# Decoder layer with four mixing branches and routed experts

A Trainium2 kernel in raw Bass, and a series of changes to it. Each change is traced through the code, then its result is given.

The kernel runs one decoder layer on 256 tokens: an adaptive normalisation, mixing branches (pooling, spatial gating, convolution, attention), a gated merge, and a feed-forward part with routed experts. Weights stream through a ring of `SLOTS` buffers filled by the sync engine, and each engine runs its own instruction stream, ordered only by named semaphores. In the opening phase the tensor engine transposes the normalised `x` into PSUM banks 4 to 7 with `turn_x`. For each quarter of the features, the vector engine forms shift and scale columns, and the scalar and vector engines each write one chunk of `hT` from the turned `x`. The tensor engine waits on `h_done` before it multiplies a quarter's chunks by the input weights in banks 0 to 3.

## The inputs

The reference program's inputs, by name, type and shape:

~~~text
x: float32 [1, 256, 1024]
c: float32 [1, 1024]
w_in: float32 [1, 1024, 6148]
b_f: float32 [1, 4]
pool_w: float32 [1, 4, 64, 64]
pool_scale: float32 [1, 256]
sg_ln_g: float32 [1, 256]
sg_ln_b: float32 [1, 256]
sg_w: float32 [1, 4, 128, 128]
sg_b: float32 [1, 4, 128]
conv_w: float32 [1, 31, 256]
conv_b: float32 [1, 256]
conv_ln_g: float32 [1, 256]
conv_ln_b: float32 [1, 256]
w_branch: float32 [1, 4, 256, 1024]
w_out: float32 [1, 1024, 1024]
mix_norm_g: float32 [1, 1024]
ffn_norm_g: float32 [1, 1024]
ada_w: float32 [1, 1024, 6144]
ada_b: float32 [1, 6144]
router_w: float32 [1, 1024, 64]
router_bias: float32 [1, 64]
exp_w1: float32 [1, 64, 1024, 256]
exp_w3: float32 [1, 64, 1024, 256]
exp_w2: float32 [1, 64, 256, 1024]
shared_w1: float32 [1, 1024, 256]
shared_w3: float32 [1, 1024, 256]
shared_w2: float32 [1, 256, 1024]
final_norm_g: float32 [1024]
~~~

## The kernel

This version passes the check below. Parts that the changes do not touch are left out, as marked.

~~~python
from contextlib import ExitStack
import concourse.bass as bass
from concourse import mybir
F32 = mybir.dt.float32
I32 = mybir.dt.int32
F32R = mybir.dt.float32r
ALU = mybir.AluOpType
ACT = mybir.ActivationFunctionType
AX = mybir.AxisListType.X
P = 128
D = 1024
T = 256
TB = T // P
KD = D // P
BW = 256
NB = 4
HEADS = 4
HD = BW // HEADS
TAPS = 31
E = 64
TOPK = 6
GROUPS = 8
TOPG = 4
ROUTE_SCALE = 2.5
FF = 256
CAP = 32
PAIRS = E // 2
MAX_PASS = P // CAP
EPS = 1e-6
NEG = -1e30
COL = {"pool": 0, "sg_u": 256, "sg_v": 512, "conv_a": 768, "conv_g": 1024, "q": 1280, "k": 1536,
       "v": 1792, "f": 2048, "gate": 2052}
RING_PAIRS = 2
SLOTS = 6 * RING_PAIRS
STEPS = PAIRS // RING_PAIRS
GROUP = 4
BODY_PAIRS = 2 * GROUP
BODIES = PAIRS // BODY_PAIRS
BODY_STEPS = BODY_PAIRS // RING_PAIRS
SPLIT = BODIES // 2
SPARE_PAIR = BODY_PAIRS - 1
SPAN = GROUP * P
UNIT = 2048
LOW, HIGH = slice(0, UNIT // 2), slice(UNIT // 2, UNIT)
MIX = ["conv_g", "conv_a", "q", "k", "v", "sg_v", "sg_u", "pool"]
CONV_AT = 4
LAG = 3
FIRST_READS = 6
AHEAD = 2
N_GATE = 16
N_EARLY = 8
QUARTERS = 4
QK = KD // QUARTERS
QUARTER_AT = 768
QUARTER_W = 1024
QUARTER_COLS = [256, 0, 512, 768]
ADA_AT = [0, 2, 1, 3, 4, 5, 8, 9, 6, 7, 10, 11]
CONV_FIRST = 15
# ... lines 59 to 69 left out
UNITS = unit_plan()
SHIFT = -len(UNITS) % SLOTS
SLOT = {u: (i + SHIFT) % SLOTS for i, u in enumerate(UNITS)}
LAST = {SLOT[u]: u for u in UNITS}
BEFORE = {u: UNITS[i - SLOTS] for i, u in enumerate(UNITS) if i >= SLOTS}
FILLS = {u: i // SLOTS for i, u in enumerate(UNITS)}
CONST = {"ident": 128, "upper": 128, "strict": 128, "ones": 256,
         "fold": 64, "fold_f": HEADS, "inv": 512, "iota": CAP, "thr": 3, "mask": 384}
C_AT, C_W = {}, 0
# ... lines 79 to 81 left out
C_EARLY = C_AT["upper"]
PARAM = {"c": 8, "mix_g": 8, "shift_b": 8, "scale_b": 8, "pool_scale": 2, "conv_b": 2, "conv_g": 2, "conv_beta": 2,
         "conv_w": 2 * TAPS, "b_f": 1}
P_AT, P_W = {}, 0
# ... lines 86 to 88 left out
MISC = {"wf": KD * 32, "sg_w": HEADS * P, "pool_w": 2 * P, "sg_g": BW, "sg_beta": BW, "sg_bias": 2 * T}
M_AT, M_W = {}, 0
# ... lines 91 to 93 left out
OUT_BANK = [6, 7, 4, 5]
def decoder_layer(nc, a, out):
    with ExitStack() as ctx:
        def sb(name, shape, dt=F32):
            return ctx.enter_context(nc.sbuf_tensor(name, shape, dt))
        def sem(name):
            return ctx.enter_context(nc.semaphore(name))
# ... lines 101 to 136 left out
        def mi(name, pattern, **kw):
            return misc[:, M_AT[name]:M_AT[name] + MISC[name]].rearrange(pattern, **kw)
# ... lines 139 to 144 left out
        PAD = TAPS - 1
        PP = 16
        KA = HD + 2
# ... lines 148 to 160 left out
        with ExitStack() as mixing:
            def early(name, shape):
                return mixing.enter_context(nc.sbuf_tensor(name, shape, F32))
# ... lines 164 to 210 left out
        def gathered_at(parity, m, k):
            return xg[:, k // 2, k % 2 * GROUP + m, :] if parity else xg[:, m, k % 2 * GROUP + k // 2, :]
        def gathered_row(parity, k):
            return xg[:, k // 2, k % 2 * GROUP:(k % 2 + 1) * GROUP, :] if parity else xg[:, :, k % 2 * GROUP + k // 2, :]
# ... lines 215 to 223 left out
        top = cm(TB, GROUPS, 8)
        gs, gt_g, eq_g, pre_g = (cm(TB, GROUPS) for _ in range(4))
        hidT_s = x_sb[:, 0, 0:4 * P].rearrange("p (b j t) -> p b j t", b=TB, j=2)
        spare_half = [gate_m, flat2]
        spare_w1 = scale_f.rearrange("p (k f) -> p k f", f=FF)
        ch = carver(shift_f, D)
        sg1, th, hid = ch(FF), ch(FF), ch(FF)
        bank = [ctx.enter_context(nc.psum_tensor(f"bank{i}", [P, 512], F32)) for i in range(8)]
        B_UNIT = [0, 1]
        B_COLS = [3, 4, 4, 4]
        B_CAST = [3, 3, 3, 3, 3, 3, 3, 2]
        B_OUT = [0, 1, 2, 3]
        B_GATH, B_HID, B_Y = 4, 5, [6, 7]
        B_FIRST = [6, 3]
        B_SCORE = [0, 1]
        B_SHARED = [7, 4]
        landed = [sem(f"landed{s}") for s in range(SLOTS)]
        w13_landed = [sem(f"w13_landed{r}") for r in range(RING_PAIRS)]
        w13_low = [sem(f"w13_low{r}") for r in range(RING_PAIRS)]
# ... lines 243 to 247 left out
        names = """x_in const_in par_in misc_in late_in bias_in v_step a_step p_step
            final_in c_sig c_rep x_sq x_var x_rstd xn_done xT_done ada_done ada_read col_done early_step early_done quarter_done acc_step ac_done h_done
            unit_done f_half f_tiled f_done f_read exp_f cum_done cum_rows  conv_done
            q_done k_done tv_done sigv_done v_var v_rstd vn_done tu_done sigu_done
            sgw_done sg_done sg_y pooled_done pool_mm pool_y zero_done
            csum_done conv_c cvar_done conv_var conv_rstd conv_n conv_sig conv_y
            logits_done logit_done exp_done prob_done pT_done pT_read av_done av_y
            gb_done merged_done branch_done acc_done cast_done cast_read out_mm
            x2_done x2_sq x2_var x2_rstd h2_done h2T_done h2T_read
# ... lines 257 to 259 left out
        S = {n: sem(n) for n in names}
        unit_read = [sem(f"unit_read{b}") for b in range(2)]
        def cn(name, lo=0, hi=None):
            at = C_AT[name]
            return const[:, at + lo:at + (CONST[name] if hi is None else hi)]
        def pr(name, lo=0, hi=None):
            at = P_AT[name]
            return par[:, at + lo:at + (PARAM[name] if hi is None else hi)]
        ident = cn("ident")
        def unit_bank(i):
            return i if i < 4 else B_UNIT[i % 2]
        def turned_x(k):
            return bank[4 + 2 * (k // 4) + k % 2][:, k // 2 % 2 * T:(k // 2 % 2 + 1) * T]
        def unit(u):
            return ring[:, SLOT[u], :]
        def linker(eng, s):
            count = [0]
            def link(ins):
                count[0] += 1
                ins.then_inc(s, 1)
                eng.wait_ge(s, count[0])
            return link
        def source(u):
            kind, i = u
            if kind == "ada" and i < N_EARLY:
                c = (i % 2) * D + (i // 2) * 256
                return a["ada_w"][0, :, c:c + 256].rearrange("(k p) n -> p k n", p=P)
            if kind == "quarter":
                return a["w_in"][0, i * QK * P:(i + 1) * QK * P, QUARTER_AT:QUARTER_AT + QUARTER_W].rearrange("(k p) n -> p k n", p=P)
            if kind == "ada":
                c = ADA_AT[i // 2] * 512
                return a["ada_w"][0, (i % 2) * 512:(i % 2 + 1) * 512, c:c + 512].rearrange("(k p) n -> p k n", p=P)
# ... lines 292 to 299 left out
        def used_up(u):
            kind, i = u
            return {"ada": (S["ada_done"], i + 1) if i < 2 else (S["early_done"], i - 1) if i < N_EARLY else (S["acc_done"], i - N_EARLY + 1),
                    "quarter": (S["quarter_done"], i + 1) if i < QUARTERS - 1 else (S["unit_done"], 4), "mix": (S["unit_done"], i + 1), "gate": (S["unit_done"], 9 + i),
                    "branch": (S["branch_done"], 4 * i + 4), "out": (S["out_mm"], 4), "sw1": (S["sh_done"], TB),
                    "sw3": (S["sh_done"], TB)}[kind]
# ... lines 306 to 309 left out
        def _(sp):
            sp.dma_start(x_sb[:, :, :], a["x"][0].rearrange("(b p) d -> p b d", p=P)).then_inc(S["x_in"], 16)
            for u in UNITS:
# ... lines 313 to 316 left out
                if len(src.shape) == 3:
                    dst = dst.rearrange("p (k n) -> p k n", k=src.shape[1])
                sp.dma_start(dst, src).then_inc(landed[SLOT[u]], 16)
            def load_13(r, e, w, it, cols=slice(0, UNIT)):
                sp.dma_start(ring[:, 6 * r + 2 * e + w, cols],
                             w13_src[w][bass.ds(it * (2 * RING_PAIRS) + (2 * r + e), 1), :, cols].rearrange("e p n -> (e p) n"))\
                  .then_inc(w13_low[r] if cols == LOW else w13_landed[r], 16)
            def load_2(r, e, it):
                sp.dma_start(ring[:, 6 * r + 4 + e, :],
                             w2_src[bass.ds(it * (2 * RING_PAIRS) + (2 * r + e), 1)].rearrange("e p n -> (e p) n"))\
                  .then_inc(w2_landed[r], 16)
# ... lines 328 to 342 left out
            def load_body(body, of):
                for j in range(BODY_STEPS):
                    for r in range(RING_PAIRS):
                        load_pair(r, body * BODY_STEPS + j, of * BODY_STEPS + j, 2 * j + r == BODY_PAIRS - 1)
            def load_spare_half(j):
                sp.wait_ge(*[(S["picked_done"], TB), (S["pair_gates"], 1)][j])
                sp.dma_start(spare_half[j], w2_src[2 * SPARE_PAIR][:, j * D:(j + 1) * D]).then_inc(spare_landed, 16)
            for r in range(RING_PAIRS):
# ... lines 351 to 354 left out
                if r:
                    sp.wait_ge(S["acc_done"], N_GATE)
                    sp.wait_ge(S["x2_done"], 4)
                    sp.wait_ge(S["x2_sq"], 4)
# ... lines 359 to 385 left out
        def _(pool):
# ... lines 387 to 389 left out
            def fill(t, value, count):
                pool.memset(t, value).then_inc(S["zero_done"], 1)
                pool.wait_ge(S["zero_done"], count)
            fill(zp[:, :, 0:PP], 0.0, 1)
            pool.wait_ge(S["early_done"], N_EARLY - 2)
            pool.dma_start(misc, a["misc"]).then_inc(S["misc_in"], 16)
            pool.dma_start(const[:, C_EARLY:], a["const"][:, C_EARLY:]).then_inc(S["misc_in"], 16)
# ... lines 397 to 400 left out
            fill(w8s[:, 0:PP], 0.0, 4)
            pool.wait_ge(S["xT_done"], 2 * KD)
            fill(qa[HD:KA, :, :], 1.0, 5)
            fill(ka[HD:KA, :, :], 1.0, 6)
# ... lines 405 to 407 left out
            pool.wait_ge(S["pT_done"], HEADS)
            pool.wait_ge(S["av_done"], 1)
            for dst, v in ((gate_m, 2), (scale_b, 4), (shift_f, 3), (gate_f, 5)):
                pool.dma_start(dst, a["ada_bp"][0:1, v * D:(v + 1) * D].partition_broadcast(P)).then_inc(S["bias_in"], 16)
            pool.dma_start(scale_f, a["ffn_norm_g"][0:1, :].partition_broadcast(P)).then_inc(S["bias_in"], 16)
# ... lines 413 to 416 left out
        def _(act):
# ... lines 418 to 420 left out
            act.wait_ge(S["par_in"], 16)
            act.activation(csig[:, :], pr("c"), ACT.Sigmoid).then_inc(S["c_sig"], 1)
            act.wait_ge(S["x_in"], 16)
            for tb in range(TB):
                link(act.activation(junk[:, :], x_sb[:, tb, :], ACT.Square, accum_out=ssq[:, tb:tb + 1]))
            act.activation(ssq[:, 2:4], ssq[:, 0:2], ACT.Copy, scale=1.0 / D).then_inc(S["x_sq"], 1)
            act.wait_ge(S["x_var"], 1)
            act.activation(rstd[:, 2:4], rstd[:, 0:2], ACT.Sqrt).then_inc(S["x_rstd"], 1)
            act.wait_ge(S["ada_done"], 2)
            act.activation(part[:, 0, :], bank[B_COLS[0]][:, :], ACT.Copy).then_inc(S["ada_read"], 1)
            for q in range(QUARTERS):
                k = QK * q + 1
                act.wait_ge(S["xT_done"], 4 * QK * (q // 2 + 1))
                act.wait_ge(S["ac_done"], 2 * (q + 1))
                act.activation(hT[:, k, :], turned_x(k), ACT.Identity,
                               bias=s_c[:, k:k + 1], scale=a_c[:, k:k + 1]).then_inc(S["h_done"], 1)
            def read_unit(i):
                act.wait_ge(S["unit_done"], i + 1)
            def ub(i):
                return bank[unit_bank(i)]
            read_unit(0)
            act.activation(sig_c[:, :, :].rearrange("p j t -> p (j t)"), ub(0)[:, :], ACT.Sigmoid).then_inc(unit_read[0], 1)
            read_unit(2)
            act.wait_ge(S["f_half"], 1)
            act.activation(f_tiles[:, :], bank[7][:, 0:T], ACT.Copy).then_inc(S["f_tiled"], 1)
            act.wait_ge(S["zero_done"], 6)
            for h in range(HEADS):
                lo = 64 * (h % 2)
                ins = act.activation(qa[0:HD, h, :], ub(2)[lo:lo + HD, (h // 2) * T:(h // 2 + 1) * T], ACT.Copy,
                                     scale=HD ** -0.5)
                ins.then_inc(unit_read[0] if h == HEADS - 1 else S["q_done"], 1)
            act.wait_ge(S["f_read"], 2)
            link(act.activation(fz[:, 2, :], fz[:, 1, :], ACT.Exp, scale=-1.0))
            act.activation(fz[:, 1, :], fz[:, 2, :], ACT.Ln, bias=1.0).then_inc(S["exp_f"], 1)
            read_unit(3)
            act.wait_ge(unit_read[1], 1)
            for h in range(HEADS):
                lo = 64 * (h % 2)
                ins = act.activation(ka[0:HD, h, :], ub(3)[lo:lo + HD, (h // 2) * T:(h // 2 + 1) * T], ACT.Copy)
                ins.then_inc(unit_read[1] if h == HEADS - 1 else S["k_done"], 1)
            act.wait_ge(S["cum_done"], 2)
            act.dma_start(qa[HD:HD + 1, :, :], fz[:, 0:1, :]).then_inc(S["cum_rows"], 16)
            act.dma_start(ka[HD + 1:HD + 2, :, :], fz[:, 1:2, :]).then_inc(S["cum_rows"], 16)
            read_unit(4)
            act.activation(v_sb[:, :, :].rearrange("p b c -> p (b c)"), ub(4)[:, :], ACT.Copy)\
               .then_inc(unit_read[0], 1)
            def exps(h):
                act.wait_ge(S["logit_done"], 3 * (h + 1))
                for qb in range(2):
                    lo, n = (0, P) if qb == 0 else (P, T)
                    act.activation(prob[:, h, lo:lo + n], logit[:, h % 2, lo:lo + n], ACT.Exp,
                                   bias=nmax[:, h, qb:qb + 1], accum_out=psum_p[:, h, qb:qb + 1])\
                       .then_inc(S["exp_done"], 1)
            def probs_turned(h):
                act.wait_ge(S["pT_done"], h + 1)
                act.activation(probT[:, h, :], bank[4 + h][:, 0:384], ACT.Copy).then_inc(S["pT_read"], 1)
            read_unit(5)
            act.activation(zv[:, :, :].rearrange("p b c -> p (b c)"), ub(5)[:, :], ACT.Copy)\
               .then_inc(unit_read[1], 1)
            exps(0)
            exps(1)
            exps(2)
            exps(3)
            read_unit(6)
            act.activation(zu[:, :, :].rearrange("p b c -> p (b c)"), ub(6)[:, :], ACT.Copy)\
               .then_inc(unit_read[0], 1)
            probs_turned(0)
            probs_turned(1)
            read_unit(7)
            act.activation(zp[:, :, PP:PP + T], ub(7)[:, :].rearrange("p (j t) -> p j t", j=2), ACT.Copy)\
               .then_inc(unit_read[1], 1)
            act.wait_ge(S["tv_done"], 1)
            act.activation(tv[:, :, :], tv[:, :, :], ACT.Sigmoid).then_inc(S["sigv_done"], 1)
            act.wait_ge(S["tu_done"], 1)
            act.activation(tu[:, :, :], tu[:, :, :], ACT.Sigmoid).then_inc(S["sigu_done"], 1)
            probs_turned(2)
            probs_turned(3)
            act.wait_ge(S["v_var"], 1)
            act.activation(rstd[:, 14:16], rstd[:, 12:14], ACT.Sqrt).then_inc(S["v_rstd"], 1)
            def gate_read(g):
                read_unit(8 + g)
                if g >= LAG + 2:
                    act.wait_ge(S["gb_done"], g - LAG - 1)
                act.activation(sig[:, g % (LAG + 2), :], ub(8 + g)[:, :], ACT.Sigmoid).then_inc(unit_read[g % 2], 1)
            gate_read(0)
            act.wait_ge(S["av_done"], 1)
            act.activation(y[:, 3, :, :].rearrange("p j t -> p (j t)"), bank[4][:, :], ACT.Copy).then_inc(S["av_y"], 1)
            for g in range(N_GATE):
                if g:
                    gate_read(g)
                if g == CONV_AT:
                    act.wait_ge(S["conv_var"], 1)
                    act.activation(mean_c[:, :], rs_c[:, :], ACT.Sqrt).then_inc(S["conv_rstd"], 1)
                    act.wait_ge(S["conv_n"], 2)
                    act.activation(sq_c[:, :, :], conv[:, :, :], ACT.Sigmoid).then_inc(S["conv_sig"], 1)
            def square_2(k):
                cols = slice((k % 2) * 512, (k % 2 + 1) * 512)
                act.wait_ge(S["x2_done"], k + 1)
                act.activation(sig[:, k % 2, :], x_sb[:, k // 2, cols], ACT.Square, scale=1.0 / 32, accum_out=ssq[:, 4 + k:5 + k])\
                   .then_inc(S["x2_sq"], 1)
            def root_2(tb):
                act.wait_ge(S["x2_var"], tb + 1)
                act.activation(rstd[:, 6 + tb:7 + tb], rstd[:, 4 + tb:5 + tb], ACT.Sqrt).then_inc(S["x2_rstd"], 1)
            def h2_turned(tb):
                for q in range(2):
                    act.wait_ge(S["h2T_done"], 2 * tb + q + 1)
                    act.activation(hT[:, 4 * q:4 * q + 4, tb * P:(tb + 1) * P],
                                   bank[OUT_BANK[2 * tb + q]][:, :].rearrange("p (k t) -> p k t", k=4), ACT.Copy)\
                       .then_inc(S["h2T_read"], 1)
            def leading(tb):
                act.activation(h_part[0][:, tb, :, :], h2[:, tb, :].rearrange("p (q k) -> p k q", k=KD), ACT.Copy)\
                   .then_inc(S["part_done"], 1)
            def score_halves(tb):
                act.wait_ge(S["sc_half"], tb + 1)
                act.activation(sc_T[:, tb, 0:P], bank[B_SCORE[tb]][:, 0:P], ACT.Copy).then_inc(S["sc_read"], 1)
            def scores(tb):
                act.wait_ge(S["sc_mm"], tb + 1)
                act.activation(score[:, tb, :], bank[B_SCORE[tb]][:, P:P + E], ACT.Sigmoid).then_inc(S["score_done"], 1)
            square_2(0)
            square_2(1)
# ... lines 541 to 552 left out
            def shared_sigmoid(tb):
                act.wait_ge(S["sh_done"], tb + 1)
                act.activation(hid_s[:, tb, :], bank[B_SHARED[tb]][:, 0:FF], ACT.Sigmoid).then_inc(S["sh_sig"], 1)
            shared_sigmoid(0)
            shared_sigmoid(1)
# ... lines 558 to 561 left out
            def body(use):
                for m in range(BODY_PAIRS):
                    n = use * BODY_PAIRS + m
                    r, step = m % 2, use * (BODY_PAIRS // 2) + m // 2
                    def copy_gathered(q):
                        act.wait_ge(S["gathered"], 2 * n + (KD + 1 + q))
                        act.activation(gathered_row(1 - m // GROUP, 2 * (m % GROUP) + q),
                                       bank[B_GATH][:, :].rearrange("p (m s) -> p m s", m=GROUP), ACT.Copy)\
                           .then_inc(S["gath_read"], 1)
                    act.wait_ge(w13_used[r], step + 1)
                    act.activation(sg1[:, :], bank[B_HID][:, 0:FF], ACT.Sigmoid).then_inc(S["sig1_done"], 1)
                    act.wait_ge(S["slot_gated"], 4 * n + 4)
                    act.activation(give[:, r, :], bank[B_Y[0]][:, 0:P], ACT.Copy)\
# ... lines 575 to 580 left out
                    act.wait_ge(S["y_gated"], 2 * n + 1)
                    act.activation(y_part[0][:, 0:512], bank[B_Y[0]][:, :], ACT.Copy).then_inc(S["y_top"], 1)
                    act.wait_ge(S["y_gated"], 2 * n + 2)
                    act.activation(y_part[0][:, 512:D], bank[B_Y[1]][:, :], ACT.Copy).then_inc(S["y_top"], 1)
            with act.Fori(0, SPLIT) as use:
                body(use)
# ... lines 587 to 602 left out
            act.wait_ge(S["x3_rstd"], 2)
            act.activation(h2[:, 0, 512:D], bank[B_OUT[1]][:, :], ACT.Copy, scale=rstd[:, 10:11]).then_inc(S["last_scaled"], 1)
        @block.vector
        def _(dve):
            link = linker(dve, S["v_step"])
            dve.wait_ge(S["c_sig"], 1)
            link(dve.tensor_tensor(cact[:, :], csig[:, :], pr("c"), ALU.mult))
            dve.tensor_copy(crep[:, :, :], cact[:, :].unsqueeze(2).to_broadcast([P, KD, 32])).then_inc(S["c_rep"], 1)
            dve.wait_ge(S["x_sq"], 1)
            link(dve.tensor_scalar(rstd[:, 0:2], ssq[:, 2:4], EPS, None, ALU.add))
            dve.reciprocal(rstd[:, 0:2], rstd[:, 0:2]).then_inc(S["x_var"], 1)
            dve.wait_ge(S["x_rstd"], 1)
            for tb in range(TB):
                dve.tensor_scalar(xn[:, tb, :], x_sb[:, tb, :], rstd[:, 2 + tb:3 + tb], None, ALU.mult)\
                   .then_inc(S["xn_done"], 1)
            def early(i):
                u = ("ada", i)
                q, half = i // 2, i % 2
                w = unit(u).rearrange("p (k n) -> p k n", k=KD)
                acc = part[:, q, half * 256:half * 256 + 256]
                dve.wait_ge(landed[SLOT[u]], 16 * (FILLS[u] + 1))
                for k in range(KD):
                    if k:
                        dve.wait_ge(S["early_step"], KD * (i - 2) + k)
                        ins = dve.scalar_tensor_tensor(out=acc, in0=w[:, k, :], scalar=cact[:, k:k + 1], in1=acc, op0=ALU.mult, op1=ALU.add)
                    else:
                        ins = dve.tensor_scalar(acc, w[:, k, :], cact[:, k:k + 1], None, ALU.mult)
                    ins.then_inc(S["early_step"], 1)
                dve.wait_ge(S["early_step"], KD * (i - 1))
                dve.sem_inc(S["early_done"], 1)
            def shift_and_scale(q):
                at = slice(QK * q, QK * (q + 1))
                dve.wait_ge(S["col_done"], q + 1)
                if q == 0:
                    link(dve.tensor_reduce(ada_c[:, q, :], bank[B_COLS[0]][:, :].rearrange("p (c q r) -> p c q r", c=4, q=4)[:, :, :, 0],
                                           AX, ALU.add))
                    sums = ada_c[:, q, :]
                else:
                    sums = bank[B_COLS[q]][:, 0:4]
                dve.tensor_tensor(s_c[:, at], sums[:, 0:2], pr("shift_b")[:, at], ALU.add).then_inc(S["ac_done"], 1)
                link(dve.tensor_tensor(ada_c[:, q, 2:4], sums[:, 2:4], pr("scale_b")[:, at], ALU.add))
                dve.scalar_tensor_tensor(out=a_c[:, at], in0=ada_c[:, q, 2:4], scalar=1.0, in1=pr("mix_g")[:, at],
                                         op0=ALU.add, op1=ALU.mult).then_inc(S["ac_done"], 1)
                dve.wait_ge(S["ac_done"], 2 * (q + 1))
                dve.wait_ge(S["xT_done"], 4 * QK * (q // 2 + 1))
                k = QK * q
                dve.tensor_scalar(hT[:, k, :], turned_x(k), a_c[:, k:k + 1], s_c[:, k:k + 1], ALU.mult, ALU.add)\
                   .then_inc(S["h_done"], 1)
            shift_and_scale(0)
            for q in range(1, QUARTERS):
                early(2 * q)
                early(2 * q + 1)
                shift_and_scale(q)
            dve.wait_ge(S["misc_in"], 32)
            for h in range(HEADS):
                dve.tensor_tensor(sgw[:, h, :], sgw[:, h, :], cn("upper"), ALU.mult).then_inc(S["sgw_done"], 1)
            dve.wait_ge(S["unit_done"], 2)
            dve.wait_ge(unit_read[0], 1)
            dve.wait_ge(S["p_step"], 1)
            dve.tensor_tensor(glu[:, :, PAD:PAD + T], bank[1][:, :].rearrange("p (j t) -> p j t", j=2),
                              sig_c[:, :, :], ALU.mult).then_inc(unit_read[1], 1)
            dve.wait_ge(S["f_done"], 1)
            dve.tensor_scalar(fz[:, 0, :], bank[7][0:HEADS, T:2 * T], par[0:HEADS, P_AT["b_f"]:P_AT["b_f"] + 1], None,
                              ALU.add).then_inc(S["f_read"], 1)
            dve.wait_ge(S["f_read"], 1)
# ... lines 668 to 674 left out
            dve.wait_ge(S["cum_done"], 1)
            dve.tensor_scalar(fz[:, 1, :], fz[:, 0, :], -1.0, None, ALU.mult).then_inc(S["cum_done"], 1)
            dve.wait_ge(unit_read[1], 1)
            def conv_taps(first, last):
                for i in range(first, last):
                    for j in range(2):
                        w = pr("conv_w", j * TAPS + i, j * TAPS + i + 1)
                        src = glu[:, j, i:i + T]
                        if i:
# ... lines 684 to 689 left out
            def accumulate(i):
# ... lines 691 to 693 left out
                acc = part2[:, m % 2, :]
                dve.wait_ge(landed[SLOT[u]], 16 * (FILLS[u] + 1))
                if half == 0 and m >= 2:
                    dve.wait_ge(S["cast_done"], m - 1)
# ... lines 698 to 719 left out
            def normalise(h):
                dve.wait_ge(S["exp_done"], 2 * (h + 1))
                link(dve.reciprocal(rden[:, h, :], psum_p[:, h, :]))
                for qb in range(2):
                    lo, n = (0, P) if qb == 0 else (P, T)
                    dve.tensor_scalar(prob[:, h, lo:lo + n], prob[:, h, lo:lo + n], rden[:, h, qb:qb + 1], None, ALU.mult)\
                       .then_inc(S["prob_done"], 1)
# ... lines 727 to 734 left out
            def gelu_inner(t, z):
                link(dve.tensor_tensor(t, z, z, ALU.mult))
                link(dve.tensor_scalar(t, t, 1.5957691216057308 * 0.044715, 1.5957691216057308, ALU.mult, ALU.add))
                return dve.tensor_tensor(t, t, z, ALU.mult)
            dve.wait_ge(unit_read[1], 3)
            gelu_inner(tv[:, :, :], zv[:, :, :]).then_inc(S["tv_done"], 1)
            dve.wait_ge(unit_read[0], 4)
            gelu_inner(tu[:, :, :], zu[:, :, :]).then_inc(S["tu_done"], 1)
            conv_taps(CONV_FIRST, CONV_FIRST + 4)
# ... lines 744 to 749 left out
            dve.reciprocal(rstd[:, 12:14], rstd[:, 12:14]).then_inc(S["v_var"], 1)
            dve.wait_ge(unit_read[1], 4)
            dve.wait_ge(S["zero_done"], 6)
            link(dve.tensor_tensor(w2s[:, :, 1:], zp[:, :, 1:], zp[:, :, 0:PP + T - 1], ALU.add))
# ... lines 754 to 778 left out
            def conv_norm_1():
                dve.wait_ge(S["csum_done"], 1)
                link(dve.tensor_scalar(mean_c[:, :], bank[7][:, 0:T], 1.0 / BW, None, ALU.mult))
                for j in range(2):
                    link(dve.tensor_tensor(conv[:, j, :], conv[:, j, :], mean_c[:, :], ALU.subtract))
                dve.tensor_tensor(sq_c[:, :, :], conv[:, :, :], conv[:, :, :], ALU.mult).then_inc(S["conv_c"], 1)
            def conv_norm_2():
                dve.wait_ge(S["cvar_done"], 1)
                link(dve.tensor_scalar(rs_c[:, :], bank[6][:, 0:T], 1.0 / BW, EPS, ALU.mult, ALU.add))
                dve.reciprocal(rs_c[:, :], rs_c[:, :]).then_inc(S["conv_var"], 1)
            def merge(g):
                dc, n = g // 4, g % 4
                dve.wait_ge(unit_read[g % 2], g // 2 + 5)
                dve.wait_ge(S["branch_done"], g + 1)
                dst = merged[:, 2 * dc:2 * dc + 2, :].rearrange("p k t -> p (k t)")
                o = dst if n == 0 else gb[:, :]
                if n and 3 * dc + n > 1:
                    dve.wait_ge(S["merged_done"], 3 * dc + n - 1)
                dve.tensor_tensor(o, bank[4 + g % 2][:, :], sig[:, g % (LAG + 2), :], ALU.mult).then_inc(S["gb_done"], 1)
                if n:
                    dve.wait_ge(S["gb_done"], g + 1)
# ... lines 800 to 850 left out
            def trailing(tb):
                dve.wait_ge(S["part_done"], tb + 1)
                dve.tensor_tensor(h_part[1][:, tb, :, :], h2[:, tb, :].rearrange("p (q k) -> p k q", k=KD),
                                  h_part[0][:, tb, :, :], ALU.subtract).then_inc(S["rest_done"], 1)
# ... lines 855 to 898 left out
            def passes_needed():
                link(dve.tensor_reduce(most[:, 2:3], most[:, 0:2], AX, ALU.max))
                link(dve.tensor_tensor(over[:, :], most[:, 2:3].to_broadcast([P, 3]), cn("thr"), ALU.is_gt))
                link(dve.tensor_reduce(most[:, 2:3], over[:, :], AX, ALU.add))
                dve.tensor_scalar(n_pass[:, :], most[:, 2:3], 1.0, None, ALU.add).then_inc(S["npass_done"], 1)
            def build(m, first, before):
                sl = slice(first, first + 2) if isinstance(first, int) else bass.ds(first, 2)
# ... lines 906 to 910 left out
                dve.wait_ge(S["take_built"], before * 2 + 2)
                dve.tensor_scalar(pos[:, :, sl], pos[:, :, sl], -float(CAP), None, ALU.add).then_inc(S["pos_next"], 1)
            def pair_gates(r, first):
                sl = slice(first, first + 2) if isinstance(first, int) else bass.ds(first, 2)
                dve.tensor_copy(turner[:, r, P:P + 8].rearrange("p (t i e) -> p t i e", t=TB, i=2), gate_parts[:, :, :, sl])\
                   .then_inc(S["pair_gates"], 1)
            def shared_product(tb):
                dve.wait_ge(S["sh_sig"], tb + 1)
                link(dve.tensor_tensor(hid_s[:, tb, :], hid_s[:, tb, :], bank[B_SHARED[tb]][:, 0:FF], ALU.mult))
                dve.tensor_tensor(hid_s[:, tb, :], hid_s[:, tb, :], bank[B_SHARED[tb]][:, FF:2 * FF], ALU.mult)\
                   .then_inc(S["sh_hid"], 1)
# ... lines 922 to 1000 left out
            link(dve.scalar_tensor_tensor(out=rstd[:, 9:10], in0=mv[:, 0, 0:1], scalar=mv[:, 0, 0:1], in1=mv[:, 0, 1:2],
                                          op0=ALU.mult, op1=ALU.add))
            link(dve.tensor_scalar(rstd[:, 9:10], rstd[:, 9:10], EPS, None, ALU.add))
            dve.reciprocal(rstd[:, 9:10], rstd[:, 9:10]).then_inc(S["x3_var"], 1)
            dve.wait_ge(S["x3_sq"], 2)
            link(dve.tensor_scalar(rstd[:, 8:9], ssq[:, 0:1], ssq[:, 1:2], EPS, ALU.add, ALU.add))
            dve.reciprocal(rstd[:, 8:9], rstd[:, 8:9]).then_inc(S["x3_var"], 1)
            for tb in (1, 0):
                dve.wait_ge(S["x3_rstd"], 2 - tb)
                for hf in range(1 + tb):
                    cols = slice(hf * 512, (hf + 1) * 512)
                    dve.scalar_tensor_tensor(out=h2[:, tb, cols], in0=bank[B_OUT[2 * tb + hf]][:, :], scalar=rstd[:, 10 + tb:11 + tb],
                                             in1=final_g[:, cols], op0=ALU.mult, op1=ALU.mult).then_inc(S["fin_done"], 1)
        @block.tensor
        def _(pe):
            def mm(o, lhsT, rhs, start=True, stop=True):
                return pe.matmul(o, lhsT, rhs, start=start, stop=stop, skip_group_check=True)
            def ready(u):
                pe.wait_ge(landed[SLOT[u]], 16 * (FILLS[u] + 1))
            def ada(i):
                u = ("ada", i)
                ready(u)
                w = unit(u).rearrange("p (k n) -> p k n", k=KD)
                for k in range(KD):
                    ins = mm(bank[B_COLS[0]][32 * (k % 4):32 * (k % 4) + 32, 256 * i:256 * i + 256], crep[:, k, :], w[:, k, :],
                             k < 4, k >= 4)
                ins.then_inc(S["ada_done"], 1)
            def turn_x(q):
                for tb in range(TB):
                    pe.wait_ge(S["xn_done"], tb + 1)
                    for k in range(QK * q, QK * (q + 1)):
                        pe.transpose(turned_x(k)[:, tb * P:(tb + 1) * P], xn[:, tb, k * P:(k + 1) * P], ident).then_inc(S["xT_done"], 1)
            def columns():
                pe.wait_ge(S["ada_read"], 1)
                for c in range(4):
                    ins = pe.transpose(bank[B_COLS[0]][:, c * P:(c + 1) * P], part[:, 0, c * P:(c + 1) * P], ident)
                ins.then_inc(S["col_done"], 1)
            def column_sums(q):
                pe.wait_ge(S["early_done"], 2 * q)
                for c in range(4):
                    ins = mm(bank[B_COLS[q]][:, c:c + 1], part[:, q, c * P:(c + 1) * P], one_c[:, :])
                ins.then_inc(S["col_done"], 1)
            def keep_busy(count):
                for i in range(count):
                    mm(bank[0][0:32, 0:256], crep[:, 0, :], crep[:, :, :].rearrange("p k n -> p (k n)"))
            def quarter(q, i):
                w = unit(("quarter", q)).rearrange("p (k n) -> p k n", k=QK)
                for m in range(2):
                    for k in range(QK):
                        at = QUARTER_COLS[i] + m * P
                        ins = mm(bank[unit_bank(i)][:, m * T:(m + 1) * T], w[:, k, at:at + P], hT[:, QK * q + k, :],
                                 q == 0 and m == 0 and k == 0, q == QUARTERS - 1 and k == QK - 1)
                if q == QUARTERS - 1:
                    ins.then_inc(S["unit_done"], 1)
                return ins
            pe.wait_ge(S["c_rep"], 1)
            keep_busy(5)
            ada(0)
            ada(1)
            pe.wait_ge(S["const_in"], 16)
            turn_x(0)
            turn_x(1)
            columns()
            pe.wait_ge(S["p_step"], 2)
            for q in range(QUARTERS):
                pe.wait_ge(S["h_done"], QK * (q + 1))
                ready(("quarter", q))
                for i in range(3):
                    quarter(q, i)
                if q == 0:
                    turn_x(2)
                    turn_x(3)
                if q + 1 < QUARTERS:
                    column_sums(q + 1)
                if q + 1 < QUARTERS:
                    quarter(q, 3).then_inc(S["quarter_done"], 1)
                else:
                    quarter(q, 3)
            def begin_unit(i, u):
                ready(u)
                pe.wait_ge(unit_read[i % 2], 1 if i == 4 else i // 2)
                return bank[unit_bank(i)], unit(u).rearrange("p (k n) -> p k n", k=KD)
            def forget_sum():
                pe.wait_ge(S["f_tiled"], 1)
                mm(bank[7][0:HEADS, T:2 * T], cn("fold_f"), f_tiles[:, :]).then_inc(S["f_done"], 1)
            def channels(i, u):
                b, w = begin_unit(i, u)
                for m in range(2):
                    for k in range(KD):
                        ins = mm(b[:, m * T:(m + 1) * T], w[:, k, m * P:(m + 1) * P], hT[:, k, :], k == 0, k == KD - 1)
                ins.then_inc(S["unit_done"], 1)
            def tokens(i, u, between=None):
                b, w = begin_unit(i, u)
                for tb in range(TB):
                    if tb and between:
                        between()
                    for k in range(KD):
                        ins = mm(b[:, tb * BW:(tb + 1) * BW], hT[:, k, tb * P:(tb + 1) * P], w[:, k, :], k == 0, k == KD - 1)
                ins.then_inc(S["unit_done"], 1)
            def logits(h):
                b = bank[4 + h]
                mm(b[:, 0:P], qa[:, h, 0:P], ka[:, h, 0:P])
                mm(b[:, P:P + T], qa[:, h, P:T], ka[:, h, :]).then_inc(S["logits_done"], 1)
            def turn_probs(h):
                pe.wait_ge(S["prob_done"], 2 * h + 2)
                for q in range(3):
                    ins = pe.transpose(bank[4 + h][:, q * P:(q + 1) * P], prob[:, h, q * P:(q + 1) * P], ident)
                ins.then_inc(S["pT_done"], 1)
# ... lines 1109 to 1113 left out
            tokens(5, ("mix", 5))
            pe.wait_ge(unit_read[0], 2)
            pe.wait_ge(S["cum_rows"], 32)
            for h in range(HEADS):
# ... lines 1118 to 1122 left out
            def attend():
                pe.wait_ge(unit_read[0], 3)
                for h in range(HEADS):
                    pe.wait_ge(S["pT_read"], HEADS if h == 0 else h + 1)
# ... lines 1127 to 1130 left out
                    ins = mm(bank[4][lo:lo + HD, c + P:c + T], v_sb[:, 1, vh], probT[:, h, T:T + P], False, True)
                ins.then_inc(S["av_done"], 1)
            def spatial():
                pe.wait_ge(S["vn_done"], TB)
# ... lines 1135 to 1141 left out
            def pool_linear():
                pe.wait_ge(S["pooled_done"], 1)
                for j in range(2):
                    ins = mm(bank[6][:, j * T:(j + 1) * T], pool_w[:, j, :], pooled[:, j, :])
                ins.then_inc(S["pool_mm"], 1)
            def channel_sum(b, src, done):
                for j in range(2):
                    ins = mm(b[:, 0:T], cn("ones", 0, P), src[:, j, :], j == 0, j == 1)
                ins.then_inc(done, 1)
            def cast(m):
                pe.wait_ge(S["acc_done"], 2 * m + 2)
                if m:
                    pe.wait_ge(S["cast_read"], min(m, 6))
                mm(bank[B_CAST[m]][:, :], cn("ones", 0, P), part2[:, m % 2, :]).then_inc(S["cast_done"], 1)
            def branch(g):
# ... lines 1157 to 1160 left out
                if g < 4:
                    pe.wait_ge(*[(S["pool_y"], 2), (S["sg_y"], 1), (S["conv_y"], 1), (S["av_y"], 1)][n])
                if g == 0:
                    pe.wait_ge(S["av_y"], 1)
                if g >= 2:
                    pe.wait_ge(S["gb_done"], g - 1)
# ... lines 1167 to 1194 left out
            def turn_h2(tb):
                pe.wait_ge(S["h2_done"], tb + 1)
                for q in range(2):
                    for k in range(4):
                        ins = pe.transpose(bank[OUT_BANK[2 * tb + q]][:, k * P:(k + 1) * P],
                                           h2[:, tb, 4 * q + k::KD], ident)
                    ins.then_inc(S["h2T_done"], 1)
            for i in range(4):
                ready(("out", i))
            for k in range(4):
# ... lines 1205 to 1208 left out
                if k == 2:
                    pe.wait_ge(S["gb_done"], N_GATE)
                if k == 3:
                    turn_h2(0)
# ... lines 1213 to 1228 left out
            def route_sum(tb):
                pe.wait_ge(S["sc_read"], tb + 1)
                mm(bank[B_SCORE[tb]][:, P:P + E], sc_T[:, tb, 0:P], cn("fold")).then_inc(S["sc_mm"], 1)
# ... lines 1232 to 1235 left out
            def shared_hidden(tb, first, last):
                for k in range(first, last):
                    ins = mm(bank[B_SHARED[tb]][:, :].rearrange("p (w f) -> p w f", w=2), hT[:, k, tb * P:(tb + 1) * P],
                             sw13[:, :, k, :], k == 0, k == KD - 1)
                if last == KD:
                    ins.then_inc(S["sh_done"], 1)
            def rank(tb):
                pe.wait_ge(S["picked_done"], tb + 1)
                mm(bank[B_SCORE[tb]][:, 256:256 + E], cn("strict"), picked[:, tb, :])
                mm(bank[B_SCORE[tb]][:, 256 + E:256 + 2 * E], cn("ones", 0, P), picked[:, tb, :]).then_inc(S["rank_done"], 1)
            def gather(group, k, to=B_GATH):
                for tb in range(TB):
                    rows = bank[to][:, :].rearrange("p (m t s) -> p m t s", m=GROUP, t=TB)[:, :, tb, :]
                    for i in range(2):
                        ins = mm(rows, h_part[i][:, tb, k, :], take[:, group, :, tb, :], i == 0, i == 1)
                ins.then_inc(S["gathered"], 1)
# ... lines 1252 to 1270 left out
            def first_gather(k):
                if k >= 2:
                    pe.wait_ge(S[first_reader[k - 2][0]], first_reader[k - 2][1])
                gather(0, k, B_FIRST[k % 2])
# ... lines 1275 to 1284 left out
            def pair_turned(before, n, r, parity, gm):
                if before:
                    pe.wait_ge(S["y_low"], n)
                pe.wait_ge(S["pair_gates"], n + 1)
                mm(bank[B_Y[0]][:, 0:P + 8], take[:, parity, gm, :, :], turner[:, r, :]).then_inc(S["gate_mm"], 1)
# ... lines 1290 to 1425 left out
_INS = ["x", "w_in", "w_branch", "w_out", "ffn_norm_g", "ada_w", "router_w", "router_bias", "exp_w1", "exp_w3", "exp_w2",
        "shared_w1", "shared_w3", "shared_w2", "final_norm_g"]
def kernel(**inputs):
# ... lines 1429 to 1438 left out
    aps = {n[:-5]: nc.dram_tensor(n, v.shape, mybir.dt.from_np(v.dtype), kind="ExternalInput").ap()
           for n, v in arrays.items()}
    out = nc.dram_tensor("out_dram", (1, T, D), F32, kind="ExternalOutput").ap()
# ... lines 1442 to 1445 left out
~~~

## The check

Each version is built for the chip and then run in the instruction-level simulator with its race detector on. The run must end, and the outputs must be finite and agree with the reference within bounds. A version can fail by a data race (a PSUM bank conflict among them), a semaphore race, a deadlock, NaN or inf, wrong values, a read of memory that it has not written, or a refusal by the build. The simulator fills memory that was never written with NaN and refuses most reads of bytes that still belong to an earlier tile.

## Change 1, to the kernel above

~~~diff
--- before.py
+++ after.py
@@ -230,7 +230,7 @@
         sg1, th, hid = ch(FF), ch(FF), ch(FF)
         bank = [ctx.enter_context(nc.psum_tensor(f"bank{i}", [P, 512], F32)) for i in range(8)]
         B_UNIT = [0, 1]
-        B_COLS = [3, 4, 4, 4]
+        B_COLS = [3, 4, 5, 6]
         B_CAST = [3, 3, 3, 3, 3, 3, 3, 2]
         B_OUT = [0, 1, 2, 3]
         B_GATH, B_HID, B_Y = 4, 5, [6, 7]
@@ -268,8 +268,6 @@
         ident = cn("ident")
         def unit_bank(i):
             return i if i < 4 else B_UNIT[i % 2]
-        def turned_x(k):
-            return bank[4 + 2 * (k // 4) + k % 2][:, k // 2 % 2 * T:(k // 2 % 2 + 1) * T]
         def unit(u):
             return ring[:, SLOT[u], :]
         def linker(eng, s):
@@ -430,9 +428,9 @@
             act.activation(part[:, 0, :], bank[B_COLS[0]][:, :], ACT.Copy).then_inc(S["ada_read"], 1)
             for q in range(QUARTERS):
                 k = QK * q + 1
-                act.wait_ge(S["xT_done"], 4 * QK * (q // 2 + 1))
+                act.wait_ge(S["xT_done"], 2 * QK * (q + 1))
                 act.wait_ge(S["ac_done"], 2 * (q + 1))
-                act.activation(hT[:, k, :], turned_x(k), ACT.Identity,
+                act.activation(hT[:, k, :], bank[4 + q][:, T:2 * T], ACT.Identity,
                                bias=s_c[:, k:k + 1], scale=a_c[:, k:k + 1]).then_inc(S["h_done"], 1)
             def read_unit(i):
                 act.wait_ge(S["unit_done"], i + 1)
@@ -644,9 +642,9 @@
                 dve.scalar_tensor_tensor(out=a_c[:, at], in0=ada_c[:, q, 2:4], scalar=1.0, in1=pr("mix_g")[:, at],
                                          op0=ALU.add, op1=ALU.mult).then_inc(S["ac_done"], 1)
                 dve.wait_ge(S["ac_done"], 2 * (q + 1))
-                dve.wait_ge(S["xT_done"], 4 * QK * (q // 2 + 1))
+                dve.wait_ge(S["xT_done"], 2 * QK * (q + 1))
                 k = QK * q
-                dve.tensor_scalar(hT[:, k, :], turned_x(k), a_c[:, k:k + 1], s_c[:, k:k + 1], ALU.mult, ALU.add)\
+                dve.tensor_scalar(hT[:, k, :], bank[4 + q][:, 0:T], a_c[:, k:k + 1], s_c[:, k:k + 1], ALU.mult, ALU.add)\
                    .then_inc(S["h_done"], 1)
             shift_and_scale(0)
             for q in range(1, QUARTERS):
@@ -1028,8 +1026,9 @@
             def turn_x(q):
                 for tb in range(TB):
                     pe.wait_ge(S["xn_done"], tb + 1)
-                    for k in range(QK * q, QK * (q + 1)):
-                        pe.transpose(turned_x(k)[:, tb * P:(tb + 1) * P], xn[:, tb, k * P:(k + 1) * P], ident).then_inc(S["xT_done"], 1)
+                    for k in range(QK):
+                        pe.transpose(bank[4 + q][:, k * T + tb * P:k * T + (tb + 1) * P],
+                                     xn[:, tb, (QK * q + k) * P:(QK * q + k + 1) * P], ident).then_inc(S["xT_done"], 1)
             def columns():
                 pe.wait_ge(S["ada_read"], 1)
                 for c in range(4):
@@ -1059,8 +1058,8 @@
             ada(1)
             pe.wait_ge(S["const_in"], 16)
             turn_x(0)
+            columns()
             turn_x(1)
-            columns()
             pe.wait_ge(S["p_step"], 2)
             for q in range(QUARTERS):
                 pe.wait_ge(S["h_done"], QK * (q + 1))
~~~

The change gives each quarter of turned `x` its own `bank[4 + q]`, spreads `B_COLS` over banks 3 to 6, narrows the `xT_done` waits to one quarter, and runs `columns` before `turn_x(1)`. Two things are to be checked: whether the scalar and vector engines' reads of one `bank[4 + q]` are kept apart, and whether `column_sums` overwrites a bank only after its turned chunks are read.

After `turn_x(0)`, bank 4 holds chunk 0 in columns 0 to 255 and chunk 1 in columns 256 to 511, on all 128 partitions. For q = 0 the scalar engine reads `bank[4 + q][:, T:2 * T]` and the vector engine reads `bank[4 + q][:, 0:T]`. Both wait for `xT_done` of 4 and `ac_done` of 2, so the second `ac_done` increment, on `a_c`, releases both. Each read increments `h_done`, which neither engine awaits before its own read. Nothing orders the two, and the Trainium skill's PSUM page counts two engines reading one bank and quadrant at once as a collision, even at disjoint columns.

`column_sums(q + 1)` writes columns 0 to 3 of `bank[4 + q]` behind `pe.wait_ge(S["h_done"], QK * (q + 1))`. Neither engine can add an increment for quarter q + 1 before those sums raise `col_done`, so the count holds one increment per engine per quarter. Both chunks are read before the overwrite, and this place holds. The unordered pair in bank 4 in the first quarter remains a data race.

Verdict: it fails with a data race.

Result: the version failed with a data race.

~~~text
PsumBankConflict: PSUM bank conflict (core 0): DVE READ(bank4) and the earlier Activation READ(bank4) both use PSUM bank 4, partitions 0-31, and nothing orders them: the earlier instruction is Activation instruction #9 and engine DVE is only synchronized with Activation instructions through #8. Two engines may not access one 2048-byte PSUM bank within the same 32-partition quadrant at the same time, reads included and whether or not their bytes overlap (here partitions 0-127 on Activation and 0-127 on DVE): the bank is one single-ported RAM per partition and the hardware does not arbitrate. On trn2 the NEFF runs to completion and NRT reports TRAINIUM_NC_ERROR_TYPE_PSUM_COLLISION (NRT_EXEC_COMPLETED_WITH_ERR, code 1004), a colliding read can return corrupted data and a colliding Activation or DVE write is mostly dropped; measured for every pairing of a PE write, an Activation read or write and a DVE read or write in one block, clean across quadrants and across banks. Order the two with a semaphore wait, or put them on different banks. (neuron-cc's scheduler fences such pairs, in a pass concourse does not run; Tile serializes the accesses to each PSUM bank.)
[cut]
~~~

## Change 2, to the kernel above

~~~diff
--- before.py
+++ after.py
@@ -430,7 +430,7 @@
             act.activation(part[:, 0, :], bank[B_COLS[0]][:, :], ACT.Copy).then_inc(S["ada_read"], 1)
             for q in range(QUARTERS):
                 k = QK * q + 1
-                act.wait_ge(S["xT_done"], 4 * QK * (q // 2 + 1))
+                act.wait_ge(S["xT_done"], 2 * QK * (q + 1))
                 act.wait_ge(S["ac_done"], 2 * (q + 1))
                 act.activation(hT[:, k, :], turned_x(k), ACT.Identity,
                                bias=s_c[:, k:k + 1], scale=a_c[:, k:k + 1]).then_inc(S["h_done"], 1)
@@ -644,7 +644,7 @@
                 dve.scalar_tensor_tensor(out=a_c[:, at], in0=ada_c[:, q, 2:4], scalar=1.0, in1=pr("mix_g")[:, at],
                                          op0=ALU.add, op1=ALU.mult).then_inc(S["ac_done"], 1)
                 dve.wait_ge(S["ac_done"], 2 * (q + 1))
-                dve.wait_ge(S["xT_done"], 4 * QK * (q // 2 + 1))
+                dve.wait_ge(S["xT_done"], 2 * QK * (q + 1))
                 k = QK * q
                 dve.tensor_scalar(hT[:, k, :], turned_x(k), a_c[:, k:k + 1], s_c[:, k:k + 1], ALU.mult, ALU.add)\
                    .then_inc(S["h_done"], 1)
~~~

The change lowers the `xT_done` count awaited before the `hT` chunks of quarters 0 and 2 from that of a pair of quarters to that of the quarter itself, leaving `turned_x` as it is. Two things are to be checked: whether `turn_x` never writes a bank of `turned_x` while either engine reads it, and whether `2 * QK * (q + 1)` covers every transpose behind the chunk read.

`turned_x` puts chunks 0 and 2 in bank 4, 1 and 3 in bank 5, 4 and 6 in bank 6, 5 and 7 in bank 7. So `turn_x(1)` writes the two banks that quarter 0 reads, and the new count of 4 for q = 0 is met by `turn_x(0)` alone. Both readers have a second condition. The vector engine awaits `col_done` of q + 1, and the scalar engine's `ac_done` of `2 * (q + 1)` comes from instructions behind that wait.

The tensor engine issues `turn_x(0)`, `turn_x(1)`, `columns()`. The Trainium skill's TensorE page states that matmuls complete in program order, and a transpose is a matmul, so the first `col_done` follows every write of `turn_x(1)`. `turn_x(2)` and `turn_x(3)` stand ahead of `column_sums(1)`, the second increment, while quarter 2 awaits the third. No turn overlaps a read.

Each `turn_x` adds `TB` times `QK`, that is 4, and the four run in quarter order. Chunks `2q` and `2q + 1` are turned in `turn_x(q)`, so counts of 4, 8, 12 and 16 cover what each quarter reads.

Verdict: it passes the check.

Result: the version passed the check.

## Change 3, to the kernel above

~~~diff
--- before.py
+++ after.py
@@ -497,17 +497,13 @@
             probs_turned(3)
             act.wait_ge(S["v_var"], 1)
             act.activation(rstd[:, 14:16], rstd[:, 12:14], ACT.Sqrt).then_inc(S["v_rstd"], 1)
-            def gate_read(g):
+            act.wait_ge(S["av_done"], 1)
+            act.activation(y[:, 3, :, :].rearrange("p j t -> p (j t)"), bank[4][:, :], ACT.Copy).then_inc(S["av_y"], 1)
+            for g in range(N_GATE):
                 read_unit(8 + g)
                 if g >= LAG + 2:
                     act.wait_ge(S["gb_done"], g - LAG - 1)
-                act.activation(sig[:, g % (LAG + 2), :], ub(8 + g)[:, :], ACT.Sigmoid).then_inc(unit_read[g % 2], 1)
-            gate_read(0)
-            act.wait_ge(S["av_done"], 1)
-            act.activation(y[:, 3, :, :].rearrange("p j t -> p (j t)"), bank[4][:, :], ACT.Copy).then_inc(S["av_y"], 1)
-            for g in range(N_GATE):
-                if g:
-                    gate_read(g)
+                act.activation(sig[:, g % (LAG + 2), :], ub(g)[:, :], ACT.Sigmoid).then_inc(unit_read[g % 2], 1)
                 if g == CONV_AT:
                     act.wait_ge(S["conv_var"], 1)
                     act.activation(mean_c[:, :], rs_c[:, :], ACT.Sqrt).then_inc(S["conv_rstd"], 1)
@@ -615,44 +611,22 @@
             for tb in range(TB):
                 dve.tensor_scalar(xn[:, tb, :], x_sb[:, tb, :], rstd[:, 2 + tb:3 + tb], None, ALU.mult)\
                    .then_inc(S["xn_done"], 1)
-            def early(i):
-                u = ("ada", i)
-                q, half = i // 2, i % 2
-                w = unit(u).rearrange("p (k n) -> p k n", k=KD)
-                acc = part[:, q, half * 256:half * 256 + 256]
-                dve.wait_ge(landed[SLOT[u]], 16 * (FILLS[u] + 1))
-                for k in range(KD):
-                    if k:
-                        dve.wait_ge(S["early_step"], KD * (i - 2) + k)
-                        ins = dve.scalar_tensor_tensor(out=acc, in0=w[:, k, :], scalar=cact[:, k:k + 1], in1=acc, op0=ALU.mult, op1=ALU.add)
-                    else:
-                        ins = dve.tensor_scalar(acc, w[:, k, :], cact[:, k:k + 1], None, ALU.mult)
-                    ins.then_inc(S["early_step"], 1)
-                dve.wait_ge(S["early_step"], KD * (i - 1))
-                dve.sem_inc(S["early_done"], 1)
-            def shift_and_scale(q):
-                at = slice(QK * q, QK * (q + 1))
-                dve.wait_ge(S["col_done"], q + 1)
-                if q == 0:
-                    link(dve.tensor_reduce(ada_c[:, q, :], bank[B_COLS[0]][:, :].rearrange("p (c q r) -> p c q r", c=4, q=4)[:, :, :, 0],
-                                           AX, ALU.add))
-                    sums = ada_c[:, q, :]
+            for i in range(4):
+                dve.wait_ge(S["col_done"], i + 1)
+                at = slice(4 * (i // 2), 4 * (i // 2) + 4)
+                link(dve.tensor_reduce(ada_c[:, i, :], bank[i][:, :].rearrange("p (c q r) -> p c q r", c=4, q=4)[:, :, :, 0],
+                                       AX, ALU.add))
+                if i % 2 == 0:
+                    dve.tensor_tensor(s_c[:, at], ada_c[:, i, :], pr("shift_b")[:, at], ALU.add).then_inc(S["ac_done"], 1)
                 else:
-                    sums = bank[B_COLS[q]][:, 0:4]
-                dve.tensor_tensor(s_c[:, at], sums[:, 0:2], pr("shift_b")[:, at], ALU.add).then_inc(S["ac_done"], 1)
-                link(dve.tensor_tensor(ada_c[:, q, 2:4], sums[:, 2:4], pr("scale_b")[:, at], ALU.add))
-                dve.scalar_tensor_tensor(out=a_c[:, at], in0=ada_c[:, q, 2:4], scalar=1.0, in1=pr("mix_g")[:, at],
-                                         op0=ALU.add, op1=ALU.mult).then_inc(S["ac_done"], 1)
-                dve.wait_ge(S["ac_done"], 2 * (q + 1))
-                dve.wait_ge(S["xT_done"], 4 * QK * (q // 2 + 1))
-                k = QK * q
-                dve.tensor_scalar(hT[:, k, :], turned_x(k), a_c[:, k:k + 1], s_c[:, k:k + 1], ALU.mult, ALU.add)\
-                   .then_inc(S["h_done"], 1)
-            shift_and_scale(0)
-            for q in range(1, QUARTERS):
-                early(2 * q)
-                early(2 * q + 1)
-                shift_and_scale(q)
+                    link(dve.tensor_tensor(ada_c[:, i, :], ada_c[:, i, :], pr("scale_b")[:, at], ALU.add))
+                    dve.scalar_tensor_tensor(out=a_c[:, at], in0=ada_c[:, i, :], scalar=1.0, in1=pr("mix_g")[:, at],
+                                             op0=ALU.add, op1=ALU.mult).then_inc(S["ac_done"], 1)
+                    dve.wait_ge(S["ac_done"], i + 1)
+                    dve.wait_ge(S["xT_done"], 2 * KD)
+                    for k in (2 * i - 2, 2 * i - 1):
+                        dve.tensor_scalar(hT[:, k, :], bank[4 + k // 2][:, (k % 2) * 256:(k % 2 + 1) * 256], a_c[:, k:k + 1],
+                                          s_c[:, k:k + 1], ALU.mult, ALU.add).then_inc(S["h_done"], 1)
             dve.wait_ge(S["misc_in"], 32)
             for h in range(HEADS):
                 dve.tensor_tensor(sgw[:, h, :], sgw[:, h, :], cn("upper"), ALU.mult).then_inc(S["sgw_done"], 1)
~~~

The change replaces `early` and `shift_and_scale` with a four-step loop over `bank[i]`, and folds `gate_read` into the gate loop, reading `ub(g)` after the `av_y` copy. Two things are to be checked: whether the `early_done`, `xT_done` and `h_done` counts that the engines await can all be reached, and whether `ub(g)` is the bank that `begin_unit` chose for gate unit `8 + g`.

`early_done` was raised by `dve.sem_inc(S["early_done"], 1)` in `early`, which is gone, while `column_sums(1)` still awaits 2. It is not even reached. The tensor engine awaits `h_done` of 2 first. The vector loop gives its first `h_done` at i = 1, behind `col_done` of 2, and the scalar engine awaits `ac_done` of 2, whose second increment is also at i = 1. That `col_done` comes only from `column_sums(1)`, so the circle closes, with `xT_done` left at 8 of 16.

For the gates, `begin_unit` takes `unit_bank(8 + g)`, bank 0 or 1, but `ub(g)` gives banks 2 and 3 for g = 2 and 3. That is a second fault, far behind.

The loop's first read comes before either. At i = 0, `col_done` of 1 from `columns()` releases a `tensor_reduce` of `bank[i][:, :]`, bank 0: columns 0, 32, up to 480 on 128 partitions. `columns()` wrote bank 3. Bank 0 has only `keep_busy`'s `bank[0][0:32, 0:256]`, since `quarter(0, 0)` sits behind `h_done`. The reduction reads PSUM that was never written.

Verdict: it reads memory that it has not written, or goes out of bounds.

Result: the version read memory that it had not written, or went out of bounds.

~~~text
RuntimeError: Attempt to read data for psum tensor bank0 (id: 1) accessed memory that's partially uninitialized
~~~

## Change 4, to the kernel above

~~~diff
--- before.py
+++ after.py
@@ -230,7 +230,7 @@
         sg1, th, hid = ch(FF), ch(FF), ch(FF)
         bank = [ctx.enter_context(nc.psum_tensor(f"bank{i}", [P, 512], F32)) for i in range(8)]
         B_UNIT = [0, 1]
-        B_COLS = [3, 4, 4, 4]
+        B_COLS = [3, 4, 5, 6]
         B_CAST = [3, 3, 3, 3, 3, 3, 3, 2]
         B_OUT = [0, 1, 2, 3]
         B_GATH, B_HID, B_Y = 4, 5, [6, 7]
~~~

The change moves the column sums of the last two quarters from bank 4 to banks 5 and 6 through `B_COLS`, leaving `turned_x` and all waits as they are. Two things are to be checked: whether the columns that `column_sums` writes hold no `turned_x` chunk still to be read, and whether no other engine accesses that bank while `column_sums` writes it or `shift_and_scale` reads it.

`column_sums` writes columns 0 to 3, now in bank 5 for quarter 2 and bank 6 for quarter 3. In `turned_x` these columns belong to chunk 1, read in quarter 0, and chunk 4, read in quarter 2. `column_sums(2)` follows `h_done` of 4 and `column_sums(3)` follows 6. An engine's increment for a quarter needs that quarter's `col_done`, on the scalar engine through `ac_done`, so these counts hold one increment per engine per quarter and both chunks are read. Chunk 6, in columns 256 to 511 of bank 6, is still unread. The Trainium skill's PSUM page states that a group's first matmul clears bits over the bank, not data, so chunk 6 survives.

Bank 5's chunks 1 and 3 are both read by the scalar engine within `h_done` of 4. While the vector engine reads the sums there, the scalar engine waits for `ac_done` of 6 and then reads bank 7. In this phase bank 6 is read by the vector engine alone: chunk 4 before the sums are written, the sums and chunk 6 behind `col_done` of 4. Every access pair is ordered.

Verdict: it passes the check.

Result: the version passed the check.
